# A change to a kernel

A Trainium2 kernel in raw Bass. Each change is traced through the code before it is run; then its result is given, and at the end why.

## The inputs

From the reference program:

~~~python
D_MODEL = 2048
BATCH = 1
SEQ = 512
DEPTH = 1
CHUNK = 64
MIX_WIDTH = D_MODEL
RET_WIDTH = MIX_WIDTH // 2
LRU_WIDTH = MIX_WIDTH - RET_WIDTH
RET_HEADS = 8
RET_HEAD_DIM = RET_WIDTH // RET_HEADS
LRU_BLOCKS = 8
LRU_BLOCK_DIM = LRU_WIDTH // LRU_BLOCKS
CONV_WIDTH = 4
LRU_C = 8.0
ROPE_BASE = 10000.0
PEER_HEADS = 8
PEER_QUERY_DIM = 256
PEER_HALF = PEER_QUERY_DIM // 2
N_KEYS = 128
N_EXPERTS = N_KEYS * N_KEYS
PEER_TOPK = 16
PEER_TOKEN_BLOCK = 128
IN_COLS = 4 * RET_WIDTH + 2 * LRU_WIDTH
DN_ALPHA = (2.0 * DEPTH) ** 0.25
DN_BETA = (8.0 * DEPTH) ** -0.25
LN_EPS = 1e-5
GN_EPS = 1e-6
kernel_name = "hybrid_retention_rglru_peer_deepnorm"
~~~

The reference program's inputs, by name, type and shape:

~~~text
x: float32 [1, 512, 2048]
positions: int32 [1, 512]
w_in: float32 [1, 2048, 6144]
w_out: float32 [1, 2048, 2048]
conv_w: float32 [1, 4, 1024]
conv_b: float32 [1, 1024]
w_ra: float32 [1, 8, 128, 128]
b_ra: float32 [1, 1024]
w_ri: float32 [1, 8, 128, 128]
b_ri: float32 [1, 1024]
lru_lambda: float32 [1, 1024]
ln1_g: float32 [1, 2048]
ln1_b: float32 [1, 2048]
w_pq: float32 [1, 2048, 2048]
sub_keys: float32 [1, 8, 2, 128, 128]
peer_u: float32 [1, 16384, 2048]
peer_v: float32 [1, 16384, 2048]
ln2_g: float32 [1, 2048]
ln2_b: float32 [1, 2048]
~~~

## The kernel

This version passes the check below. Parts that the changes do not touch are left out, as marked.

~~~python
from contextlib import ExitStack
import concourse.bass as bass
from concourse import mybir
F32 = mybir.dt.float32
I32 = mybir.dt.int32
U32 = mybir.dt.uint32
ALU = mybir.AluOpType
ACT = mybir.ActivationFunctionType
AX = mybir.AxisListType
P = 128
SEQ = 512
D = 2048
TT = SEQ // P
KT = D // P
HEADS = 8
CHUNK = 64
K = 16
NKEYS = 128
NW = 4
BANK = 512
COLS = 512
NG = 8
ALPHA = 2.0 ** 0.25
LN_EPS = 1e-5
GN_EPS = 1e-6
LRU_C = 8.0
NEG = -3.0e38
ROUND = 1.5 * 2.0 ** 23
U_VG, U_LRU, U_QK, U_OUT, U_PQ, U_END = 0, 16, 32, 48, 64, 80
def two_pi_parts():
    import math
    parts, rest = [], 2 * math.pi
    for n in range(4):
        step = 2.0 ** (-9 - 12 * n)
        part = float(int(rest / step)) * step if n < 3 else rest
        parts.append(part)
        rest -= part
    return parts
def build(nc, x_tok, x_t, positions, w_units, gate_w, chan, sub_t, ln1_t, ln_rows, peer_u, peer_v,
          ident_c, decay_c, freq_c, iota_c, out):
    ctx = ExitStack()
    with ctx:
        def sb(name, shape, dt=F32):
            return ctx.enter_context(nc.sbuf_tensor(name, shape, dt))
        def sem(name):
            return ctx.enter_context(nc.semaphore(name))
        big = sb("big", [P, KT * SEQ + 2 * NKEYS])
        vg = sb("vg", [P, TT, D])
        ring = sb("ring", [P, NG, D])
        h_tok = sb("h_tok", [P, TT, D])
        rows = sb("rows", [P, 2, D])
        work = sb("work", [P, 10 * BANK])
        mid = sb("mid", [P, 4 * BANK])
        ident = sb("ident", [P, P])
        iota = sb("iota", [P, K])
        chan_sb = sb("chan_sb", [P, 8, HEADS])
        c8 = sb("c8", [P, HEADS])
        small = sb("small", [P, 128])
        topk = sb("topk", [P, 200])
        gates = sb("gates", [P, 2, K])
        eidx = sb("eidx", [P, 2, K], U32)
        freq = sb("freq", [P, 1])
        ln1_col = sb("ln1_col", [P, 2, KT])
        xT = big[:, 0:KT * SEQ].rearrange("p (k t) -> p k t", k=KT)
        keys = big[:, :].rearrange("p (g n) -> p g n", n=2 * NKEYS)
        keys_by_unit = big[:, 0:KT * SEQ].rearrange("p (t m n) -> p t m n", t=TT, n=NKEYS)
        hT = vg[:, :, :].rearrange("p t d -> p (t d)").rearrange("p (k t) -> p k t", k=KT)
        mixT = ring[:, 0:4, :].rearrange("p s d -> p (s d)").rearrange("p (k t) -> p k t", k=KT)
        wslot = [ring[:, NG - NW + s, :] for s in range(NW)]
# ... lines 70 to 77 left out
        probs = work[:, 6 * BANK:10 * BANK].rearrange("p (i t) -> p i t", i=TT)
        normed = mid[:, 2 * BANK:3 * BANK].rearrange("p (c e) -> p c e", c=TT)
        qpT = [w[0], w[1]]
        diag = work[:, 0:4 * BANK].rearrange("p (j t) -> p j t", j=K)
        y_out = work[:, 4 * BANK:8 * BANK]
        s_cp, s_low = work[:, 4096:4352], work[:, 4352:4480]
        cand, cand_low = work[:, 4480:4736], work[:, 4736:4992]
        pick = mid[:, 0:256].rearrange("p (k j) -> p k j", j=K)
        pick2 = mid[:, 256:512].rearrange("p (k j) -> p k j", j=K)
        alpha_id = mid[:, 512:640]
        act_u = mid[:, 640:656]
        act_g = mid[:, 656:672]
        wgt = mid[:, 672:688]
        v1, v2 = topk[:, 0:16], topk[:, 16:32]
        i1, i2, ci = topk[:, 32:48].bitcast(U32), topk[:, 48:64].bitcast(U32), topk[:, 64:80].bitcast(U32)
        i1f, i2f = topk[:, 80:96], topk[:, 96:112]
        vs = topk[:, 112:128]
        c1, c2 = topk[:, 128:144].bitcast(U32), topk[:, 144:160].bitcast(U32)
        cf, e1 = topk[:, 160:176], topk[:, 176:192]
        ssum, rsum = topk[:, 192:193], topk[:, 193:194]
        stats = small[:, 0:96].rearrange("p (t c s) -> p t c s", t=TT, c=4)
        mv = small[:, 96:104].rearrange("p (t s) -> p t s", t=TT)
        sd, rstd = small[:, 104:108], small[:, 108:112]
# ... lines 101 to 103 left out
        psum = ctx.enter_context(nc.psum_tensor("psum", [P, 8, BANK], F32))
        def bank(n):
            return psum[:, n, :]
        x_landed = [sem(f"x_landed{n}") for n in range(4)]
        w_landed = [sem(f"w_landed{n}") for n in range(NW)]
        consts_landed = sem("consts_landed")
# ... lines 110 to 113 left out
        rows2_landed = sem("rows2_landed")
        sub_landed = sem("sub_landed")
        units_done = sem("units_done")
# ... lines 117 to 133 left out
        var_ready = sem("var_ready")
        sd_ready = sem("sd_ready")
# ... lines 136 to 140 left out
        ln1_normed = sem("ln1_normed")
        h_tr = sem("h_tr")
        h_copied = sem("h_copied")
        h_ready = sem("h_ready")
        qp_copied = sem("qp_copied")
        key_mm = sem("key_mm")
        keys_copied = sem("keys_copied")
        picked = sem("picked")
        exp_in = sem("exp_in")
        exp_out = sem("exp_out")
        g_landed = [sem(f"g_landed{n}") for n in range(NG)]
        slot_seen_free = sem("slot_seen_free")
        u_used = sem("u_used")
        v_used = sem("v_used")
        gelu_out = sem("gelu_out")
        diag_ready = sem("diag_ready")
        acc_read = sem("acc_read")
        y_ready = sem("y_ready")
        y_stored = sem("y_stored")
        y_free = sem("y_free")
        out_v = out.rearrange("b (t p) d -> (b t) p d", p=P)
        block = ctx.enter_context(nc.Block())
        @block.sync
        def _(sp):
            for s in range(NW):
                sp.dma_start(xT[:, 4 * s:4 * s + 4, :], x_t[s]).then_inc(x_landed[s], 16)
                sp.dma_start(wslot[s], w_units[s]).then_inc(w_landed[s], 16)
            with sp.Fori(1, U_END // NW) as r:
                for s in range(NW):
                    sp.wait_ge(units_done, NW * r + s + 1 - NW)
                    sp.dma_start(wslot[s], w_units[NW * r + s]).then_inc(w_landed[s], 16)
            sp.sem_inc(y_free, 1)
            with sp.Fori(0, TT) as t:
                sp.wait_ge(y_ready, t + 1)
                sp.dma_start(out_v[t], y_out).then_inc(y_stored, 16)
                sp.wait_ge(y_stored, 16 * (t + 1))
                sp.sem_inc(y_free, 1)
        @block.scalar
        def _(act):
            act.dma_start(chan_sb[:, :, :], chan).then_inc(consts_landed, 16)
            act.dma_start(freq[:, :], freq_c).then_inc(consts_landed, 16)
            act.dma_start(pos_i, positions.partition_broadcast(P)).then_inc(consts_landed, 16)
            act.dma_start(ident[:, :], ident_c).then_inc(consts_landed, 16)
            act.dma_start(iota[:, :], iota_c).then_inc(consts_landed, 16)
            act.dma_start(ln1_col[:, :, :], ln1_t).then_inc(consts_landed, 16)
            act.dma_start(decay, decay_c).then_inc(decay_landed, 16)
            act.dma_start(h_tok[:, :, :], x_tok).then_inc(tok_landed, 16)
            act.wait_ge(lam_ready, 1)
            act.activation(lam[2], lam[1], ACT.Exp, scale=-1.0).then_inc(lam_ready, 1)
# ... lines 190 to 230 left out
            def peer_q(n, p):
                act.wait_ge(units_done, U_PQ + n + 1)
                if not isinstance(n, int) or n >= 2:
                    act.wait_ge(key_mm, n - 1)
                act.activation(qpT[p], bank(p), ACT.Copy).then_inc(qp_copied, 1)
            def peer_s(n, p):
                act.wait_ge(key_mm, n + 1)
                act.activation(keys_by_unit[:, :, bass.ds(n, 1), :].rearrange("p t a n -> p t (a n)"),
                               bank(2 + p).rearrange("p (t n) -> p t n", t=TT),
                               ACT.Copy).then_inc(keys_copied, 1)
# ... lines 241 to 246 left out
                    peer_q(4 * r + m, m % 2)
                    peer_s(4 * r + m - 1, (m - 1) % 2)
            peer_s(15, 1)
            act.wait_ge(h_ready, 1)
            act.dma_start(rows[:, :, :], ln_rows[2:4].partition_broadcast(P)).then_inc(rows2_landed, 16)
            def softmax(g):
                act.wait_ge(exp_in, g + 1)
                act.activation(e1, cf, ACT.Exp, accum_out=ssum).then_inc(exp_out, 1)
            softmax(0)
            with act.Fori(0, TT) as t:
                with act.Fori(0, HEADS) as h:
                    act.wait_ge(u_used, (t * HEADS + h) * K + K)
                    act.activation(act_g, act_u, ACT.Gelu_apprx_tanh).then_inc(gelu_out, 1)
                    softmax(t * HEADS + h + 1)
                act.wait_ge(var_ready, HEADS + 2 + t)
                act.activation(sd[:, 0:1], sd[:, 0:1], ACT.Sqrt).then_inc(sd_ready, 1)
        @block.gpsimd
        def _(pool):
            for p in range(2):
                pool.dma_start(wgate[:, p, :, :], gate_w[p]).then_inc(gate_landed[p], 16)
            with pool.Fori(1, HEADS // 2) as r:
                for p in range(2):
                    pool.wait_ge(gates_mm, 2 * r + p - 1)
                    pool.dma_start(wgate[:, p, :, :], gate_w[2 * r + p]).then_inc(gate_landed[p], 16)
            def gather(slot, table, par, j):
                pool.sem_inc(slot_seen_free, 1)
                pool.indirect_dma_start(ring[:, slot, :], None, table,
                                        bass.IndirectOffsetOnAxis(eidx[:, par, j:j + 1], 0)
                                        ).then_inc(g_landed[slot], 16)
            with pool.Fori(0, TT * HEADS // 2) as r:
                for par in range(2):
                    g = 2 * r + par
                    pool.wait_ge(picked, g + 1)
                    for j in range(K):
                        s = j % NG
                        if j < NG:
                            pool.wait_ge(v_used, K * g + j + NG + 1)
                        else:
                            pool.wait_ge(u_used, K * g + j - NG + 1)
                        gather(s, peer_u, par, j)
                    for j in range(K):
                        s = j % NG
                        if j < NG:
                            pool.wait_ge(u_used, K * g + j + NG + 1)
                        else:
                            pool.wait_ge(v_used, K * g + K + j - NG + 1)
                        gather(s, peer_v, par, j)
        @block.vector
        def _(dve):
            dve.wait_ge(consts_landed, 16 * 6)
            lam_in = chan_sb[:, 7, :]
            dve.scalar_tensor_tensor(out=lam[1], in0=lam_in, scalar=-1.0, in1=lam_in, op0=ALU.mult, op1=ALU.max).then_inc(lam_ready, 1)
            dve.wait_ge(lam_ready, 2)
# ... lines 300 to 349 left out
            def conv(g, p):
                dve.wait_ge(units_done, U_LRU + 2 * g + 1)
                src = bank(4 * p)
                def tap(n):
                    return chan_sb[:, n, bass.ds(g, 1)]
                dve.tensor_scalar(xc[p], src, tap(3), tap(4), ALU.mult, ALU.add)
                for back in range(1, 4):
                    dve.drain()
                    last = dve.scalar_tensor_tensor(out=xc[p][:, back:SEQ], in0=src[:, 0:SEQ - back],
                                                    scalar=tap(3 - back), in1=xc[p][:, back:SEQ],
                                                    op0=ALU.mult, op1=ALU.add)
                last.then_inc(conv_done, 1)
# ... lines 362 to 389 left out
            def rotate(src, dst, done):
                dve.tensor_tensor(rot[0], src, cosT, ALU.mult)
                dve.tensor_tensor(rot[1][0:64], src[64:128], sinT[64:128], ALU.mult)
                dve.tensor_tensor(rot[1][64:128], src[0:64], sinT[0:64], ALU.mult)
                dve.drain()
                dve.tensor_tensor(dst, rot[0], rot[1], ALU.add).then_inc(done, 1)
                dve.drain()
            def rotate_q(h, p):
                dve.wait_ge(units_done, U_QK + 2 * h + 1)
                rotate(bank(p), qT[p], rot_q)
            def rotate_k(h, p):
                dve.wait_ge(units_done, U_QK + 2 * h + 2)
                rotate(bank(2 + p), kT[p], rot_k)
            def mask(h):
                for i in range(TT):
                    n = SEQ - P * i
                    dve.wait_ge(scores_mm, TT * h + i + 1)
                    dve.tensor_tensor(probs[:, i, 0:n], bank(4 + i % 2)[:, 0:n],
                                      decay[:, bass.ds(h, 1), 0:n].rearrange("p a t -> p (a t)"),
                                      ALU.mult).then_inc(masked, 1)
# ... lines 410 to 465 left out
            for t in range(TT):
                dve.tensor_scalar(h_tok[:, t, :], h_tok[:, t, :], mv[:, t, 0:1], rstd[:, t:t + 1],
                                  ALU.subtract, ALU.mult).then_inc(ln1_normed, 1)
            dve.wait_ge(rows_landed, 16)
            dve.wait_ge(h_tr, KT)
            for t in range(TT):
                dve.drain()
                dve.tensor_tensor(h_tok[:, t, :], h_tok[:, t, :], rows[:, 0, :], ALU.mult)
                dve.drain()
                last = dve.tensor_tensor(h_tok[:, t, :], h_tok[:, t, :], rows[:, 1, :], ALU.add)
            last.then_inc(h_ready, 1)
            def top16(vals, idx, src, low):
                dve.max(vals[:, 0:8], src)
                dve.drain()
                dve.max_index(idx[:, 0:8], vals[:, 0:8], src)
                dve.match_replace(low, vals[:, 0:8], src, NEG)
                dve.drain()
                dve.max(vals[:, 8:16], low)
                dve.drain()
                dve.max_index(idx[:, 8:16], vals[:, 8:16], low)
                dve.drain()
            def over_j(ap):
                return ap.rearrange("p (k a) -> p k a", a=1).broadcast_to([P, K, K])
            def over_k(ap):
                return ap.rearrange("p (a j) -> p a j", a=1).broadcast_to([P, K, K])
            def choose(g, par):
                dve.drain()
                dve.tensor_copy(s_cp, keys[:, bass.ds(g, 1), :].rearrange("p a n -> p (a n)"))
                dve.drain()
                top16(v1, i1, s_cp[:, 0:NKEYS], s_low)
                top16(v2, i2, s_cp[:, NKEYS:2 * NKEYS], s_low)
                dve.tensor_tensor(cand.rearrange("p (k j) -> p k j", j=K), over_j(v1), over_k(v2), ALU.add)
                dve.tensor_copy(i1f, i1)
                dve.tensor_copy(i2f, i2)
                dve.drain()
                top16(vs, ci, cand, cand_low)
                dve.tensor_scalar(c1, ci, 4, None, ALU.logical_shift_right)
                dve.tensor_scalar(c2, ci, 15, None, ALU.bitwise_and)
                dve.drain()
                dve.tensor_copy(cf, c1)
                dve.drain()
                dve.tensor_tensor(pick, over_j(cf), over_k(iota[:, :]), ALU.is_equal)
                dve.drain()
                dve.tensor_tensor(pick2, pick, over_k(i1f), ALU.mult)
                dve.drain()
                dve.tensor_reduce(e1, pick2, AX.X, ALU.add)
                dve.tensor_copy(cf, c2)
                dve.drain()
                dve.tensor_tensor(pick, over_j(cf), over_k(iota[:, :]), ALU.is_equal)
                dve.drain()
                dve.tensor_tensor(pick2, pick, over_k(i2f), ALU.mult)
                dve.drain()
                dve.tensor_reduce(cf, pick2, AX.X, ALU.add)
                dve.drain()
                dve.scalar_tensor_tensor(out=eidx[:, par, :], in0=e1, scalar=float(NKEYS), in1=cf,
                                         op0=ALU.mult, op1=ALU.add).then_inc(picked, 1)
                dve.drain()
                dve.tensor_scalar(cf, vs, vs[:, 0:1], None, ALU.subtract).then_inc(exp_in, 1)
                dve.wait_ge(exp_out, g + 1)
                dve.reciprocal(rsum, ssum)
                dve.drain()
                dve.tensor_scalar(gates[:, par, :], e1, rsum, None, ALU.mult)
                dve.drain()
            dve.wait_ge(keys_copied, 2 * HEADS)
            dve.tensor_scalar(alpha_id, ident[:, :], ALPHA, None, ALU.mult)
            dve.memset(keys[:, TT * HEADS, :], 0.0)
            dve.drain().then_inc(acc_read, 1)
            choose(0, 0)
            dve.wait_ge(rows2_landed, 16)
            with dve.Fori(0, TT) as t:
                with dve.Fori(0, HEADS // 2) as hp:
                    for par in range(2):
                        g = t * HEADS + 2 * hp + par
                        row = h_tok[:, bass.ds(t, 1), :].rearrange("p a d -> p (a d)")
                        for j in range(K):
                            s = j % NG
                            dve.wait_ge(g_landed[s], 16 * (4 * g + j // NG + 1))
                            dve.scalar_tensor_tensor(out=ring[:, s, :], in0=ring[:, s, :], scalar=1.0,
                                                     in1=row, op0=ALU.mult, op1=ALU.mult,
                                                     accum_out=act_u[:, j:j + 1]).then_inc(u_used, 1)
                        dve.wait_ge(gelu_out, g + 1)
                        dve.tensor_tensor(wgt, act_g, gates[:, par, :], ALU.mult)
                        dve.drain()
                        dve.wait_ge(v_used, K * g + K)
                        dve.tensor_tensor(diag, ident[:, :].rearrange("p (a t) -> p a t", a=1).broadcast_to([P, K, P]),
                                          wgt.rearrange("p (j a) -> p j a", a=1).broadcast_to([P, K, P]),
                                          ALU.mult).then_inc(diag_ready, 1)
                        choose(g + 1, 1 - par)
                dve.wait_ge(v_used, K * HEADS * (t + 1) + K)
                for c in range(4):
                    dve.bn_stats(stats[:, 0, c, :], bank(c))
                dve.drain()
                dve.bn_aggr(mv[:, 0, :], stats[:, 0, :, :])
                dve.drain()
                dve.tensor_scalar(sd[:, 0:1], mv[:, 0, 1:2], LN_EPS, None, ALU.add).then_inc(var_ready, 1)
                dve.wait_ge(sd_ready, HEADS + 2 + t)
                dve.reciprocal(rstd[:, 0:1], sd[:, 0:1])
                dve.drain()
                dve.wait_ge(y_free, t + 1)
                dve.tensor_scalar(y_out, psum[:, 0:4, :].rearrange("p a n -> p (a n)"), mv[:, 0, 0:1],
                                  rstd[:, 0:1], ALU.subtract, ALU.mult).then_inc(acc_read, 1)
                dve.drain()
                dve.tensor_tensor(y_out, y_out, rows[:, 0, :], ALU.mult)
                dve.drain()
                dve.tensor_tensor(y_out, y_out, rows[:, 1, :], ALU.add).then_inc(y_ready, 1)
        @block.tensor
        def _(pe):
            def stationary_unit(dst, slot, source, wait=None):
                wt = wslot[slot].rearrange("p (k n) -> p k n", n=P)
                for k in range(KT):
                    if wait is not None:
                        pe.wait_ge(wait, k + 1)
                    mm = pe.matmul(dst, wt[:, k, :], source[:, k, :], start=(k == 0), stop=(k == KT - 1))
                mm.then_inc(units_done, 1)
# ... lines 580 to 602 left out
            def lru_gates(g, p):
                pe.wait_ge(gate_landed[p], 8 * (g - p) + 16)
                pe.wait_ge(conv_done, g + 1)
                pe.matmul(bank(4 * p + 2), wgate[:, p, 0, :], xc[p], start=True, stop=True)
                pe.matmul(bank(4 * p + 3), wgate[:, p, 1, :], xc[p], start=True, stop=True).then_inc(gates_mm, 1)
            def lru_block(g, p, first):
                pe.wait_ge(w_landed[2 * p], 16 * (U_LRU // 4) + 8 * (g - p) + 16)
                if not first:
                    pe.wait_ge(lru_done, g - 1)
                stationary_unit(bank(4 * p), 2 * p, xT)
            def lru_block_gr(g, p):
                pe.wait_ge(w_landed[2 * p + 1], 16 * (U_LRU // 4) + 8 * (g - p) + 16)
                stationary_unit(bank(4 * p + 1), 2 * p + 1, xT)
# ... lines 616 to 628 left out
            def head_q(h, p, first):
                pe.wait_ge(w_landed[2 * p], 16 * (U_QK // 4) + 8 * (h - p) + 16)
                if not first:
                    pe.wait_ge(rot_q, h - 1)
                stationary_unit(bank(p), 2 * p, xT)
            def head_k(h, p, first):
                pe.wait_ge(w_landed[2 * p + 1], 16 * (U_QK // 4) + 8 * (h - p) + 16)
                if not first:
                    pe.wait_ge(rot_k, h - 1)
                stationary_unit(bank(2 + p), 2 * p + 1, xT)
            def scores(h, p, first=False):
                pe.wait_ge(rot_q, h + 1)
                pe.wait_ge(rot_k, h + 1)
                for i in range(TT):
                    if not (first and i < 2):
                        pe.wait_ge(masked, TT * h + i - 1)
                    pe.matmul(bank(4 + i % 2)[:, 0:SEQ - P * i], kT[p][:, P * i:P * i + P],
                              qT[p][:, P * i:SEQ], start=True, stop=True).then_inc(scores_mm, 1)
            def outputs(h, p):
                pe.wait_ge(masked, TT * (h + 1))
                for c in range(TT):
                    for i in range(c + 1):
                        mm = pe.matmul(bank(6 + p)[:, P * c:P * c + P], probs[:, i, P * (c - i):P * (c - i + 1)],
                                       vg[:, i, bass.ds(P * h, P)], start=(i == 0), stop=(i == c))
                mm.then_inc(o_mm, 1)
# ... lines 654 to 669 left out
            def turn_retention(q):
                if q != 2:
                    return
                for h in range(HEADS):
                    pe.wait_ge(ret_done, h + 1)
                    if h >= 3:
                        pe.wait_ge(ret_copied, h - 2)
                    for t in range(TT):
                        mm = pe.transpose(bank(4 + h % 3)[:, P * t:P * t + P],
                                          vg[:, t, 1024 + P * h:1024 + P * h + P], ident[:, :])
                    mm.then_inc(ret_tr, 1)
                pe.wait_ge(ret_copied, HEADS)
# ... lines 682 to 695 left out
            def queries(n, p, slot, r, first):
                pe.wait_ge(w_landed[slot], 16 * (U_PQ // 4 + r + 1))
                if not first:
                    pe.wait_ge(qp_copied, n - 1)
                stationary_unit(bank(p), slot, hT)
            def key_scores(n, p, first):
                pe.wait_ge(qp_copied, n + 1)
                if not first:
                    pe.wait_ge(keys_copied, n - 1)
                for t in range(TT):
                    mm = pe.matmul(bank(2 + p)[:, P * t:P * t + P], qpT[p][:, P * t:P * t + P],
                                   sub_sb[:, bass.ds(n, 1), :].rearrange("p a k -> p (a k)"),
                                   start=True, stop=True)
                mm.then_inc(key_mm, 1)
# ... lines 710 to 717 left out
                    queries(n, m % 2, m, r, False)
                    key_scores(n - 1, (m - 1) % 2, False)
            key_scores(15, 1, False)
            pe.sem_inc(v_used, K)
            with pe.Fori(0, TT) as t:
                pe.wait_ge(acc_read, t + 1)
                for c in range(4):
                    pe.matmul(bank(c), alpha_id, h_tok[:, bass.ds(t, 1), c * BANK:(c + 1) * BANK
                                                       ].rearrange("p a d -> p (a d)"),
                              start=True, stop=False, skip_group_check=True)
                with pe.Fori(0, HEADS) as h:
                    g = t * HEADS + h
                    pe.wait_ge(diag_ready, g + 1)
                    for j in range(K):
                        s = j % NG
                        pe.wait_ge(g_landed[s], 16 * (4 * g + 2 + j // NG + 1))
                        for c in range(4):
                            mm = pe.matmul(bank(c), diag[:, j, :], ring[:, s, c * BANK:(c + 1) * BANK],
                                           start=False, stop=True, skip_group_check=True)
                        mm.then_inc(v_used, 1)
_OUT_SHAPE = (1, SEQ, D)
def _constants():
    import numpy as np
    half = P // 2
    freq = (10000.0 ** (-(np.arange(half, dtype=np.float32)) / np.float32(half))).astype(np.float32)
    m = np.arange(P)[:, None]
    c = np.arange(SEQ)[None, :]
    same, later = c // CHUNK == m // CHUNK, c // CHUNK > m // CHUNK
    gap = np.where(same, np.abs(c - m), c - m).astype(np.float64)
    decay = np.zeros((P, HEADS, SEQ), np.float32)
    for h in range(HEADS):
        gamma = 1.0 - 2.0 ** (-5.0 - h)
        decay[:, h, :] = np.where(same | later, gamma ** np.maximum(gap, 0.0), 0.0) * P ** -0.5
    return {
        "ident_c": np.eye(P, dtype=np.float32),
        "decay_c": decay,
        "freq_c": np.concatenate([freq, freq])[:, None],
        "iota_c": np.tile(np.arange(K, dtype=np.float32), (P, 1)),
    }
def _stationary(wt, columns):
    return wt[:, columns].reshape(KT, P, -1, P).transpose(2, 1, 0, 3).reshape(-1, P, KT * P)
def _moving(wt, order):
    t = wt.reshape(KT, P, -1, COLS)[order]
    return t.reshape(4, 4, P, -1, COLS).transpose(3, 0, 2, 1, 4).reshape(-1, P, 4 * COLS)
def kernel(x, positions, w_in, w_out, conv_w, conv_b, w_ra, b_ra, w_ri, b_ri, lru_lambda,
# ... lines 763 to 767 left out
    def turns(a, b):
        return np.concatenate([np.r_[s + P * n:s + P * n + P] for n in range(HEADS) for s in (a, b)])
    natural = list(range(KT))
# ... lines 771 to 778 left out
        np.asarray(a)[0] for a in (conv_b, b_ra, b_ri, lru_lambda)]
    arrays = {
        "x_tok": np.ascontiguousarray(x.reshape(TT, P, D).transpose(1, 0, 2)),
        "x_t": np.ascontiguousarray(x.T.reshape(4, 4, P, SEQ).transpose(0, 2, 1, 3)),
        "positions": np.ascontiguousarray(positions),
        "w_units": np.ascontiguousarray(units),
        "gate_w": np.ascontiguousarray(np.stack([np.asarray(w_ra)[0], np.asarray(w_ri)[0]], 1)
                                       .transpose(0, 2, 1, 3)),
        "chan": np.ascontiguousarray(np.stack(per_channel).reshape(8, HEADS, P).transpose(2, 0, 1)),
        "sub_t": np.ascontiguousarray(np.asarray(sub_keys)[0].reshape(KT, NKEYS, P).transpose(2, 0, 1)),
# ... lines 789 to 796 left out
    aps = {n: nc.dram_tensor(n, a.shape, mybir.dt.from_np(a.dtype), kind="ExternalInput").ap()
           for n, a in arrays.items()}
    out = nc.dram_tensor("out", _OUT_SHAPE, F32, kind="ExternalOutput").ap()
    build(nc, out=out, **aps)
# ... lines 801 to 803 left out
~~~

## The check

Each version is built for the chip and then run in the instruction-level simulator with its race detector on. The run must end, and the outputs must be finite and agree with the reference within bounds. A version can fail by a data race, a semaphore race, a deadlock, NaN or inf, wrong values, a read of memory that it has not written, or a refusal by the build. The simulator fills memory that was never written with NaN and refuses most reads of bytes that still belong to an earlier tile. The race detector takes semaphore waits and drains, with what follows from them, as order. Queue order serves between TensorE's matmuls and transposes, except in the row-tile case below; on another engine it does not order a compute instruction's write after an earlier compute instruction's read, whatever the distance. It also counts as data races, when nothing orders them, two engines on one PSUM bank and 32-partition quadrant, reads included; two matmuls from different row tiles of one tiling mode into one bank and quadrant; and two Pool instructions in which different Q7 cores both read or both write the same 16 partitions, the cores being counted from each operand's start partition. A wait on an engine's compute instruction covers its earlier compute instructions. Most reads of SBUF or PSUM bytes last written under another tensor's name are refused, padding included.

## Change 1, to the kernel above

~~~diff
--- before.py
+++ after.py
@@ -20,13 +20,18 @@
 BANK = 512
 COLS = 512
 NG = 8
+NG1 = 4
+EXPERTS = NKEYS * NKEYS
+CHUNKS = EXPERTS // COLS
+DENSE = TT - 1
 ALPHA = 2.0 ** 0.25
 LN_EPS = 1e-5
 GN_EPS = 1e-6
 LRU_C = 8.0
 NEG = -3.0e38
 ROUND = 1.5 * 2.0 ** 23
-U_VG, U_LRU, U_QK, U_OUT, U_PQ, U_END = 0, 16, 32, 48, 64, 80
+U_VG, U_LRU, U_QK, U_OUT, U_PQ, U_PEER = 0, 16, 32, 48, 64, 80
+U_END = U_PEER + NW * CHUNKS
 def two_pi_parts():
     import math
     parts, rest = [], 2 * math.pi
@@ -36,8 +41,8 @@
         parts.append(part)
         rest -= part
     return parts
-def build(nc, x_tok, x_t, positions, w_units, gate_w, chan, sub_t, ln1_t, ln_rows, peer_u, peer_v,
-          ident_c, decay_c, freq_c, iota_c, out):
+def build(nc, x_tok, x_t, positions, w_units, u_units, gate_w, chan, sub_t, ln1_t, ln_rows, peer_u, peer_v,
+          ident_c, decay_c, freq_c, iota_c, base_c, out):
     ctx = ExitStack()
     with ctx:
         def sb(name, shape, dt=F32):
@@ -57,9 +62,8 @@
         c8 = sb("c8", [P, HEADS])
         small = sb("small", [P, 128])
         topk = sb("topk", [P, 200])
-        gates = sb("gates", [P, 2, K])
-        eidx = sb("eidx", [P, 2, K], U32)
         freq = sb("freq", [P, 1])
+        base = sb("base", [P, TT * HEADS + 1])
         ln1_col = sb("ln1_col", [P, 2, KT])
         xT = big[:, 0:KT * SEQ].rearrange("p (k t) -> p k t", k=KT)
         keys = big[:, :].rearrange("p (g n) -> p g n", n=2 * NKEYS)
@@ -78,16 +82,21 @@
         probs = work[:, 6 * BANK:10 * BANK].rearrange("p (i t) -> p i t", i=TT)
         normed = mid[:, 2 * BANK:3 * BANK].rearrange("p (c e) -> p c e", c=TT)
         qpT = [w[0], w[1]]
-        diag = work[:, 0:4 * BANK].rearrange("p (j t) -> p j t", j=K)
-        y_out = work[:, 4 * BANK:8 * BANK]
-        s_cp, s_low = work[:, 4096:4352], work[:, 4352:4480]
-        cand, cand_low = work[:, 4480:4736], work[:, 4736:4992]
+        score_st = work[:, 0:3072].rearrange("p (b t e) -> p b t e", b=2, t=DENSE)
+        s_cp, s_low = work[:, 3072:3328], work[:, 3328:3456]
+        cand, cand_low = work[:, 3456:3712], work[:, 3712:3968]
+        eidx = work[:, 3968:4496].bitcast(U32)
+        vidx = work[:, 4496:5024].bitcast(U32)
+        gates = mid[:, 768:1296]
+        acc0 = rows[:, 0, :]
+        rows2 = vg[:, 0:2, :]
         pick = mid[:, 0:256].rearrange("p (k j) -> p k j", j=K)
         pick2 = mid[:, 256:512].rearrange("p (k j) -> p k j", j=K)
-        alpha_id = mid[:, 512:640]
-        act_u = mid[:, 640:656]
-        act_g = mid[:, 656:672]
-        wgt = mid[:, 672:688]
+        act_u = mid[:, 512:544].rearrange("p (b j) -> p b j", b=2)
+        act_g = mid[:, 544:560]
+        wgt = mid[:, 560:576]
+        eidx_st = mid[:, 576:608].bitcast(U32).rearrange("p (b j) -> p b j", b=2)
+        vidx_st = mid[:, 608:640].bitcast(U32).rearrange("p (b j) -> p b j", b=2)
         v1, v2 = topk[:, 0:16], topk[:, 16:32]
         i1, i2, ci = topk[:, 32:48].bitcast(U32), topk[:, 48:64].bitcast(U32), topk[:, 64:80].bitcast(U32)
         i1f, i2f = topk[:, 80:96], topk[:, 96:112]
@@ -141,11 +150,9 @@
         ln1_normed = sem("ln1_normed")
         h_tr = sem("h_tr")
         h_copied = sem("h_copied")
-        h_ready = sem("h_ready")
         qp_copied = sem("qp_copied")
         key_mm = sem("key_mm")
         keys_copied = sem("keys_copied")
-        picked = sem("picked")
         exp_in = sem("exp_in")
         exp_out = sem("exp_out")
         g_landed = [sem(f"g_landed{n}") for n in range(NG)]
@@ -153,11 +160,16 @@
         u_used = sem("u_used")
         v_used = sem("v_used")
         gelu_out = sem("gelu_out")
-        diag_ready = sem("diag_ready")
-        acc_read = sem("acc_read")
+        score_bank_done = sem("score_bank_done")
+        score_copied = sem("score_copied")
+        score_stored = [sem("score_stored0"), sem("score_stored1")]
+        staged = sem("staged")
+        val_landed = [sem("val_landed0"), sem("val_landed1")]
+        wgt_ready = sem("wgt_ready")
         y_ready = sem("y_ready")
         y_stored = sem("y_stored")
-        y_free = sem("y_free")
+        products = nc.dram_tensor("products", (DENSE * P * EXPERTS, 1), F32, kind="Internal").ap()
+        products_v = products.rearrange("(t p e) a -> p t (e a)", t=DENSE, e=EXPERTS)
         out_v = out.rearrange("b (t p) d -> (b t) p d", p=P)
         block = ctx.enter_context(nc.Block())
         @block.sync
@@ -165,16 +177,21 @@
             for s in range(NW):
                 sp.dma_start(xT[:, 4 * s:4 * s + 4, :], x_t[s]).then_inc(x_landed[s], 16)
                 sp.dma_start(wslot[s], w_units[s]).then_inc(w_landed[s], 16)
-            with sp.Fori(1, U_END // NW) as r:
+            with sp.Fori(1, U_PEER // NW) as r:
                 for s in range(NW):
                     sp.wait_ge(units_done, NW * r + s + 1 - NW)
                     sp.dma_start(wslot[s], w_units[NW * r + s]).then_inc(w_landed[s], 16)
-            sp.sem_inc(y_free, 1)
-            with sp.Fori(0, TT) as t:
+            with sp.Fori(0, CHUNKS) as c:
+                for s in range(NW):
+                    sp.wait_ge(units_done, U_PEER + NW * c + s + 1 - NW)
+                    sp.dma_start(wslot[s], u_units[NW * c + s]).then_inc(w_landed[s], 16)
+            sp.wait_ge(y_ready, 1)
+            sp.dma_start(out_v[0], acc0).then_inc(y_stored, 16)
+            with sp.Fori(1, TT) as t:
                 sp.wait_ge(y_ready, t + 1)
-                sp.dma_start(out_v[t], y_out).then_inc(y_stored, 16)
-                sp.wait_ge(y_stored, 16 * (t + 1))
-                sp.sem_inc(y_free, 1)
+                sp.dma_start(out_v[t], h_tok[:, bass.ds(t, 1), :].rearrange("p a d -> p (a d)")
+                             ).then_inc(y_stored, 16)
+            sp.wait_ge(y_stored, 16 * TT)
         @block.scalar
         def _(act):
             act.dma_start(chan_sb[:, :, :], chan).then_inc(consts_landed, 16)
@@ -183,6 +200,7 @@
             act.dma_start(ident[:, :], ident_c).then_inc(consts_landed, 16)
             act.dma_start(iota[:, :], iota_c).then_inc(consts_landed, 16)
             act.dma_start(ln1_col[:, :, :], ln1_t).then_inc(consts_landed, 16)
+            act.dma_start(base[:, :], base_c).then_inc(consts_landed, 16)
             act.dma_start(decay, decay_c).then_inc(decay_landed, 16)
             act.dma_start(h_tok[:, :, :], x_tok).then_inc(tok_landed, 16)
             act.wait_ge(lam_ready, 1)
@@ -247,19 +265,47 @@
                     peer_q(4 * r + m, m % 2)
                     peer_s(4 * r + m - 1, (m - 1) % 2)
             peer_s(15, 1)
-            act.wait_ge(h_ready, 1)
-            act.dma_start(rows[:, :, :], ln_rows[2:4].partition_broadcast(P)).then_inc(rows2_landed, 16)
             def softmax(g):
                 act.wait_ge(exp_in, g + 1)
                 act.activation(e1, cf, ACT.Exp, accum_out=ssum).then_inc(exp_out, 1)
+            def chunk(c, b, first):
+                if not first:
+                    act.wait_ge(score_stored[b], 8 * (c - b))
+                for t in range(DENSE):
+                    act.wait_ge(score_bank_done, DENSE * c + t + 1)
+                    act.activation(score_st[:, b, t, :], bank(DENSE * b + t), ACT.Copy).then_inc(score_copied, 1)
+                act.wait_ge(score_copied, DENSE * (c + 1) + 2 * DENSE)
+                act.dma_start(products_v[:, :, bass.ds(c * COLS, COLS)], score_st[:, b, :, :]
+                              ).then_inc(score_stored[b], 16)
+            def sparse_group(h, first):
+                act.wait_ge(u_used, h * K + K)
+                act.activation(act_g, act_u[:, 0, :], ACT.Gelu_apprx_tanh).then_inc(gelu_out, 1)
+                softmax(4 * h + 1)
+                chunk(4 * h, 0, first)
+                chunk(4 * h + 1, 1, first)
+                for n in (2, 3, 4):
+                    softmax(4 * h + n)
+                chunk(4 * h + 2, 0, False)
+                chunk(4 * h + 3, 1, False)
+            act.sem_inc(score_copied, 2 * DENSE)
             softmax(0)
-            with act.Fori(0, TT) as t:
-                with act.Fori(0, HEADS) as h:
-                    act.wait_ge(u_used, (t * HEADS + h) * K + K)
-                    act.activation(act_g, act_u, ACT.Gelu_apprx_tanh).then_inc(gelu_out, 1)
-                    softmax(t * HEADS + h + 1)
+            sparse_group(0, True)
+            with act.Fori(1, HEADS) as h:
+                sparse_group(h, False)
+            act.wait_ge(units_done, U_END)
+            act.dma_start(rows2, ln_rows[2:4].partition_broadcast(P)).then_inc(rows2_landed, 16)
+            def ln2_sd(t):
                 act.wait_ge(var_ready, HEADS + 2 + t)
                 act.activation(sd[:, 0:1], sd[:, 0:1], ACT.Sqrt).then_inc(sd_ready, 1)
+            ln2_sd(0)
+            with act.Fori(1, TT) as t:
+                with act.Fori(0, HEADS // 2) as hp:
+                    for par in range(2):
+                        g = HEADS * t + 2 * hp + par
+                        act.wait_ge(val_landed[par], 16 * K * (4 * (t - 1) + hp + 1))
+                        act.wait_ge(wgt_ready, g)
+                        act.activation(act_g, act_u[:, par, :], ACT.Gelu_apprx_tanh).then_inc(gelu_out, 1)
+                ln2_sd(t)
         @block.gpsimd
         def _(pool):
             for p in range(2):
@@ -268,32 +314,40 @@
                 for p in range(2):
                     pool.wait_ge(gates_mm, 2 * r + p - 1)
                     pool.dma_start(wgate[:, p, :, :], gate_w[2 * r + p]).then_inc(gate_landed[p], 16)
-            def gather(slot, table, par, j):
+            def gather(dst, table, idx, landed):
                 pool.sem_inc(slot_seen_free, 1)
-                pool.indirect_dma_start(ring[:, slot, :], None, table,
-                                        bass.IndirectOffsetOnAxis(eidx[:, par, j:j + 1], 0)
-                                        ).then_inc(g_landed[slot], 16)
-            with pool.Fori(0, TT * HEADS // 2) as r:
+                pool.indirect_dma_start(dst, None, table, bass.IndirectOffsetOnAxis(idx, 0)
+                                        ).then_inc(landed, 16)
+            with pool.Fori(0, HEADS) as g:
+                pool.wait_ge(staged, g + 1)
+                for j in range(K):
+                    s = j % NG1
+                    if j >= NG1:
+                        pool.wait_ge(u_used, K * g + j - NG1 + 1)
+                    gather(ring[:, s, :], peer_u, eidx_st[:, 0, j:j + 1], g_landed[s])
+                for j in range(K):
+                    s = j % NG1
+                    if j < NG1:
+                        pool.wait_ge(u_used, K * g + K - NG1 + j + 1)
+                    else:
+                        pool.wait_ge(v_used, K * g + j - NG1 + 1)
+                    gather(ring[:, s, :], peer_v, eidx_st[:, 0, j:j + 1], g_landed[s])
+            for b in range(2):
+                pool.wait_ge(score_stored[b], 16 * CHUNKS // 2)
+            pool.wait_ge(units_done, U_END)
+            with pool.Fori(HEADS // 2, TT * HEADS // 2) as r:
                 for par in range(2):
                     g = 2 * r + par
-                    pool.wait_ge(picked, g + 1)
+                    pool.wait_ge(staged, g + 1)
+                    for j in range(K):
+                        gather(act_u[:, par, j:j + 1], products, vidx_st[:, par, j:j + 1], val_landed[par])
                     for j in range(K):
                         s = j % NG
-                        if j < NG:
-                            pool.wait_ge(v_used, K * g + j + NG + 1)
-                        else:
-                            pool.wait_ge(u_used, K * g + j - NG + 1)
-                        gather(s, peer_u, par, j)
-                    for j in range(K):
-                        s = j % NG
-                        if j < NG:
-                            pool.wait_ge(u_used, K * g + j + NG + 1)
-                        else:
-                            pool.wait_ge(v_used, K * g + K + j - NG + 1)
-                        gather(s, peer_v, par, j)
+                        pool.wait_ge(v_used, K * g + j - NG + 1)
+                        gather(ring[:, s, :], peer_v, eidx_st[:, par, j:j + 1], g_landed[s])
         @block.vector
         def _(dve):
-            dve.wait_ge(consts_landed, 16 * 6)
+            dve.wait_ge(consts_landed, 16 * 7)
             lam_in = chan_sb[:, 7, :]
             dve.scalar_tensor_tensor(out=lam[1], in0=lam_in, scalar=-1.0, in1=lam_in, op0=ALU.mult, op1=ALU.max).then_inc(lam_ready, 1)
             dve.wait_ge(lam_ready, 2)
@@ -472,8 +526,8 @@
                 dve.drain()
                 dve.tensor_tensor(h_tok[:, t, :], h_tok[:, t, :], rows[:, 0, :], ALU.mult)
                 dve.drain()
-                last = dve.tensor_tensor(h_tok[:, t, :], h_tok[:, t, :], rows[:, 1, :], ALU.add)
-            last.then_inc(h_ready, 1)
+                dve.tensor_tensor(h_tok[:, t, :], h_tok[:, t, :], rows[:, 1, :], ALU.add)
+            dve.drain()
             def top16(vals, idx, src, low):
                 dve.max(vals[:, 0:8], src)
                 dve.drain()
@@ -488,8 +542,7 @@
                 return ap.rearrange("p (k a) -> p k a", a=1).broadcast_to([P, K, K])
             def over_k(ap):
                 return ap.rearrange("p (a j) -> p a j", a=1).broadcast_to([P, K, K])
-            def choose(g, par):
-                dve.drain()
+            def choose(g):
                 dve.tensor_copy(s_cp, keys[:, bass.ds(g, 1), :].rearrange("p a n -> p (a n)"))
                 dve.drain()
                 top16(v1, i1, s_cp[:, 0:NKEYS], s_low)
@@ -517,57 +570,85 @@
                 dve.drain()
                 dve.tensor_reduce(cf, pick2, AX.X, ALU.add)
                 dve.drain()
-                dve.scalar_tensor_tensor(out=eidx[:, par, :], in0=e1, scalar=float(NKEYS), in1=cf,
-                                         op0=ALU.mult, op1=ALU.add).then_inc(picked, 1)
+                span = bass.ds(g * K, K)
+                dve.scalar_tensor_tensor(out=e1, in0=e1, scalar=float(NKEYS), in1=cf, op0=ALU.mult,
+                                         op1=ALU.add)
+                dve.drain()
+                dve.tensor_copy(eidx[:, span], e1)
+                dve.tensor_scalar(vidx[:, span], e1, base[:, bass.ds(g, 1)], None, ALU.add)
                 dve.drain()
                 dve.tensor_scalar(cf, vs, vs[:, 0:1], None, ALU.subtract).then_inc(exp_in, 1)
                 dve.wait_ge(exp_out, g + 1)
                 dve.reciprocal(rsum, ssum)
                 dve.drain()
-                dve.tensor_scalar(gates[:, par, :], e1, rsum, None, ALU.mult)
+                dve.tensor_scalar(gates[:, span], e1, rsum, None, ALU.mult)
                 dve.drain()
             dve.wait_ge(keys_copied, 2 * HEADS)
-            dve.tensor_scalar(alpha_id, ident[:, :], ALPHA, None, ALU.mult)
             dve.memset(keys[:, TT * HEADS, :], 0.0)
-            dve.drain().then_inc(acc_read, 1)
-            choose(0, 0)
+            dve.drain()
+            choose(0)
+            dve.tensor_scalar(acc0, h_tok[:, 0, :], ALPHA, None, ALU.mult)
+            dve.drain()
+            def stage(g, par):
+                dve.tensor_copy(vidx_st[:, par, :], vidx[:, bass.ds(g * K, K)])
+                dve.tensor_copy(eidx_st[:, par, :], eidx[:, bass.ds(g * K, K)])
+                dve.drain().then_inc(staged, 1)
+            def weigh(g):
+                dve.wait_ge(gelu_out, g + 1)
+                dve.tensor_tensor(wgt, act_g, gates[:, bass.ds(g * K, K)], ALU.mult).then_inc(wgt_ready, 1)
+                dve.wait_ge(wgt_ready, g + 1)
+            def add_rows(g, acc, slots, landed):
+                for j in range(K):
+                    s = j % slots
+                    dve.wait_ge(g_landed[s], landed(s, j // slots))
+                    if j:
+                        dve.wait_ge(v_used, K * g + j)
+                    dve.scalar_tensor_tensor(out=acc, in0=ring[:, s, :], scalar=wgt[:, j:j + 1], in1=acc,
+                                             op0=ALU.mult, op1=ALU.add).then_inc(v_used, 1)
+                dve.wait_ge(v_used, K * g + K)
+            def second_ln(t, acc):
+                for c in range(4):
+                    dve.bn_stats(stats[:, 0, c, :], acc[:, c * BANK:(c + 1) * BANK])
+                dve.drain()
+                dve.bn_aggr(mv[:, 0, :], stats[:, 0, :, :])
+                dve.drain()
+                dve.tensor_scalar(sd[:, 0:1], mv[:, 0, 1:2], LN_EPS, None, ALU.add).then_inc(var_ready, 1)
+                dve.wait_ge(sd_ready, HEADS + 2 + t)
+                dve.reciprocal(rstd[:, 0:1], sd[:, 0:1])
+                dve.drain()
+                dve.tensor_scalar(acc, acc, mv[:, 0, 0:1], rstd[:, 0:1], ALU.subtract, ALU.mult)
+                dve.drain()
+                dve.tensor_tensor(acc, acc, rows2[:, 0, :], ALU.mult)
+                dve.drain()
+                dve.tensor_tensor(acc, acc, rows2[:, 1, :], ALU.add).then_inc(y_ready, 1)
+            with dve.Fori(0, HEADS) as g:
+                stage(g, 0)
+                for j in range(K):
+                    s = j % NG1
+                    dve.wait_ge(g_landed[s], 16 * (8 * g + j // NG1 + 1))
+                    dve.scalar_tensor_tensor(out=ring[:, s, :], in0=ring[:, s, :], scalar=1.0,
+                                             in1=h_tok[:, 0, :], op0=ALU.mult, op1=ALU.mult,
+                                             accum_out=act_u[:, 0, j:j + 1]).then_inc(u_used, 1)
+                choose(4 * g + 1)
+                weigh(g)
+                add_rows(g, acc0, NG1, lambda s, n: 16 * (8 * g + 4 + n + 1))
+                for n in (2, 3, 4):
+                    choose(4 * g + n)
+            stage(HEADS, 0)
             dve.wait_ge(rows2_landed, 16)
-            with dve.Fori(0, TT) as t:
+            second_ln(0, acc0)
+            with dve.Fori(1, TT) as t:
+                acc = h_tok[:, bass.ds(t, 1), :].rearrange("p a d -> p (a d)")
+                dve.tensor_scalar(acc, acc, ALPHA, None, ALU.mult)
+                dve.drain()
                 with dve.Fori(0, HEADS // 2) as hp:
                     for par in range(2):
                         g = t * HEADS + 2 * hp + par
-                        row = h_tok[:, bass.ds(t, 1), :].rearrange("p a d -> p (a d)")
-                        for j in range(K):
-                            s = j % NG
-                            dve.wait_ge(g_landed[s], 16 * (4 * g + j // NG + 1))
-                            dve.scalar_tensor_tensor(out=ring[:, s, :], in0=ring[:, s, :], scalar=1.0,
-                                                     in1=row, op0=ALU.mult, op1=ALU.mult,
-                                                     accum_out=act_u[:, j:j + 1]).then_inc(u_used, 1)
-                        dve.wait_ge(gelu_out, g + 1)
-                        dve.tensor_tensor(wgt, act_g, gates[:, par, :], ALU.mult)
-                        dve.drain()
-                        dve.wait_ge(v_used, K * g + K)
-                        dve.tensor_tensor(diag, ident[:, :].rearrange("p (a t) -> p a t", a=1).broadcast_to([P, K, P]),
-                                          wgt.rearrange("p (j a) -> p j a", a=1).broadcast_to([P, K, P]),
-                                          ALU.mult).then_inc(diag_ready, 1)
-                        choose(g + 1, 1 - par)
-                dve.wait_ge(v_used, K * HEADS * (t + 1) + K)
-                for c in range(4):
-                    dve.bn_stats(stats[:, 0, c, :], bank(c))
-                dve.drain()
-                dve.bn_aggr(mv[:, 0, :], stats[:, 0, :, :])
-                dve.drain()
-                dve.tensor_scalar(sd[:, 0:1], mv[:, 0, 1:2], LN_EPS, None, ALU.add).then_inc(var_ready, 1)
-                dve.wait_ge(sd_ready, HEADS + 2 + t)
-                dve.reciprocal(rstd[:, 0:1], sd[:, 0:1])
-                dve.drain()
-                dve.wait_ge(y_free, t + 1)
-                dve.tensor_scalar(y_out, psum[:, 0:4, :].rearrange("p a n -> p (a n)"), mv[:, 0, 0:1],
-                                  rstd[:, 0:1], ALU.subtract, ALU.mult).then_inc(acc_read, 1)
-                dve.drain()
-                dve.tensor_tensor(y_out, y_out, rows[:, 0, :], ALU.mult)
-                dve.drain()
-                dve.tensor_tensor(y_out, y_out, rows[:, 1, :], ALU.add).then_inc(y_ready, 1)
+                        stage(g + 1, 1 - par)
+                        weigh(g)
+                        add_rows(g, acc, NG, lambda s, n: (16 * 8 * HEADS if s < NG1 else 0)
+                                 + 16 * (2 * (g - HEADS) + n + 1))
+                second_ln(t, acc)
         @block.tensor
         def _(pe):
             def stationary_unit(dst, slot, source, wait=None):
@@ -718,23 +799,25 @@
                     queries(n, m % 2, m, r, False)
                     key_scores(n - 1, (m - 1) % 2, False)
             key_scores(15, 1, False)
-            pe.sem_inc(v_used, K)
-            with pe.Fori(0, TT) as t:
-                pe.wait_ge(acc_read, t + 1)
-                for c in range(4):
-                    pe.matmul(bank(c), alpha_id, h_tok[:, bass.ds(t, 1), c * BANK:(c + 1) * BANK
-                                                       ].rearrange("p a d -> p (a d)"),
-                              start=True, stop=False, skip_group_check=True)
-                with pe.Fori(0, HEADS) as h:
-                    g = t * HEADS + h
-                    pe.wait_ge(diag_ready, g + 1)
-                    for j in range(K):
-                        s = j % NG
-                        pe.wait_ge(g_landed[s], 16 * (4 * g + 2 + j // NG + 1))
-                        for c in range(4):
-                            mm = pe.matmul(bank(c), diag[:, j, :], ring[:, s, c * BANK:(c + 1) * BANK],
-                                           start=False, stop=True, skip_group_check=True)
-                        mm.then_inc(v_used, 1)
+            pe.wait_ge(keys_copied, 2 * HEADS)
+            with pe.Fori(0, CHUNKS // 2) as r:
+                for b in range(2):
+                    c = 2 * r + b
+                    for q in range(4):
+                        pe.wait_ge(w_landed[q], 16 * (U_PEER // NW + c + 1))
+                        ut = wslot[q].rearrange("p (k n) -> p k n", n=COLS)
+                        for t in range(DENSE):
+                            if q == 0:
+                                pe.wait_ge(score_copied, DENSE * c + t + 1)
+                            for k in range(4):
+                                mm = pe.matmul(bank(DENSE * b + t), hT[:, 4 * q + k, P * (t + 1):P * (t + 2)],
+                                               ut[:, k, :], start=(q == 0 and k == 0), stop=(q == 3 and k == 3))
+                            if q == 3:
+                                mm.then_inc(score_bank_done, 1)
+                        if q < 3:
+                            mm.then_inc(units_done, 1)
+                        else:
+                            pe.drain().then_inc(units_done, 1)
 _OUT_SHAPE = (1, SEQ, D)
 def _constants():
     import numpy as np
@@ -752,6 +835,8 @@
         "ident_c": np.eye(P, dtype=np.float32),
         "decay_c": decay,
         "freq_c": np.concatenate([freq, freq])[:, None],
+        "base_c": ((np.clip(np.arange(TT * HEADS + 1) // HEADS - 1, 0, DENSE - 1) * P)[None, :]
+                   + np.arange(P)[:, None]).astype(np.float32) * EXPERTS,
         "iota_c": np.tile(np.arange(K, dtype=np.float32), (P, 1)),
     }
 def _stationary(wt, columns):
@@ -782,6 +867,7 @@
         "x_t": np.ascontiguousarray(x.T.reshape(4, 4, P, SEQ).transpose(0, 2, 1, 3)),
         "positions": np.ascontiguousarray(positions),
         "w_units": np.ascontiguousarray(units),
+        "u_units": np.ascontiguousarray(_moving(np.asarray(peer_u)[0].T, natural)),
         "gate_w": np.ascontiguousarray(np.stack([np.asarray(w_ra)[0], np.asarray(w_ri)[0]], 1)
                                        .transpose(0, 2, 1, 3)),
         "chan": np.ascontiguousarray(np.stack(per_channel).reshape(8, HEADS, P).transpose(2, 0, 1)),
~~~

### Trace

1. Hunks in order.
- Constants: `NG1 = 4`, `EXPERTS` = 16384, `CHUNKS` = 32, `DENSE` = 3, `U_END` = 208.
- `build` gains `u_units`, `base_c`; tensors `gates`, `eidx` go, `base` [128, 33] comes.
- Views: `score_st` work 0:3072, `s_cp`..`cand_low` 3072:3968, `eidx` 3968:4496, `vidx` 4496:5024; `gates` mid 768:1296; `act_u`, `act_g`, `wgt`, `eidx_st`, `vidx_st` mid 512:640; `acc0` = rows[:,0]; `rows2` = vg[:,0:2].
- Semaphores: `h_ready`, `picked`, `diag_ready`, `acc_read`, `y_free` removed; score, `staged`, `val_landed`, `wgt_ready` added; DRAM `products`.
- SP: 128 `u_units` loads into `wslot`; stores from `acc0` and `h_tok`.
- ACT: `base` load, `chunk`, `sparse_group`, `rows2` load, second gelu loop.
- Pool: groups 0..7 on slots 0..3; groups 8..31 gather `products` and `peer_v` on slots 0..7.
- DVE: `consts_landed` 112, `choose(g)`, `stage`, `weigh`, `add_rows`, `second_ln`.
- PE: dense scores in banks 0..5. Host: `base_c`, `u_units`.

2. Space and bounds. SBUF loses 256 B per partition and gains 132 B. `work` ends at 5024 of 5120. `eidx`, `vidx`, `gates` hold 528 = 33 × 16; the last `choose` is 4·7+4 = 32, span 512:528, `base` column 32 of 33. Seven DMAs increment `consts_landed`, matching `16 * 7`. The place of `sub_sb` and the earlier users of `mid` are left out; the printed PE reads of `sub_sb` precede `dve.wait_ge(keys_copied, 2 * HEADS)`, which precedes all new DVE writes.

3. Weight ring. SP at c=0 waits `units_done` 77..80, the four last query units; at c=31, s=3 it waits 204, the drain of chunk 30. Each slot had 20 loads, so chunk c lands at 16·(21+c), as PE waits. PE adds 4 per chunk (three matmuls, one `pe.drain()`), ending at 208. Pool writes slots 4..7 only after `pool.wait_ge(units_done, U_END)`; before that `NG1` keeps it on 0..3.

4. PSUM. Can PE overwrite a bank under an ACT read? `score_copied` starts at 6 by `act.sem_inc`. PE waits 3c+t+1: c=0,1 need 1..6; c=2, t=0 needs 7, the copy of chunk 0 bank 0; c=31, t=2 needs 96, copy 90, chunk 29 bank 5. The `sem_inc` is no completion signal for `peer_s`, but `pe.wait_ge(keys_copied, 2 * HEADS)` covers banks 2, 3, and `key_scores(15, ...)` waited `qp_copied` 16 for banks 0, 1; that wait on ACT also covers its earlier instructions. The Trainium skill, "PSUM — Partial Sum Buffer", says a first matmul clears the written-bits of its own bank only; each t has its own bank with `start` at q=0, k=0, so the three open groups stay apart. ACT reads a bank after `score_bank_done` 3c+t+1. DVE touches no PSUM here.

5. `score_st` and `products`. ACT waits its own copies (3(c+1)+6) before the DMA. Reuse: c=2, b=0 waits 16; c=3, b=1 waits 16; c=31 waits 240, each the total of stores issued so far on that semaphore. `qpT` under `score_st` was last read by `key_scores`, before any `score_bank_done`. Pool waits 256 on both halves, so all 32 column blocks of `products` are written before the first gather.

6. Values. `_moving(peer_u.T)` orders (chunk, q, p, k, col), so unit 4c+q, slice k is K-tile 4q+k, matching `hT[:, 4 * q + k, ...]`; bank t holds tokens of tile t+1. Flat index is (t·128+p)·16384+e; `base_c` for g=8 gives p·16384, for g=31 (256+p)·16384. Maximum 6,291,455 is under 2^24, where the Trainium skill, "VectorE: DVE Perf Modes", says integer operands stay exact. The writer of `hT` is left out; the queries read the same view.

7. Groups 0..7. Pool waits `staged` g+1, raised by a drain after `add_rows(g-1)` waited `v_used` 16g, so slots 0..3 are free for j<4. U gather j=4 waits `u_used` 16g+1 (slot 0 consumed); V gather j=0 waits 16g+13 (U j=12, slot 0); V j=4 waits `v_used` 16g+1. Eight landings per slot per group: DVE waits 16(8g+1..4), then 16(8g+5..8); total 1024 per slot. `eidx_st[:, 0]` is rewritten by `stage(g+1)` after all 32 landings were waited. `act_u[:, 0]` is rewritten after `weigh` waited `gelu_out`; `act_g` after `u_used`, whose increments follow `wgt_ready`.

8. Deadlock in that phase? ACT order: gelu h, softmax 4h+1, two chunks, softmax 4h+2..4h+4, two chunks. DVE order: 16 products, `choose(4g+1)`, `weigh`, `add_rows`, three `choose`. Both give 33 `exp_in`/`exp_out`. The chunks depend on PE and SP, which there wait only on ACT copies, `w_landed` and `units_done`. After the loop ACT loads `rows2` once `units_done` is 208 (last `hT` read), DVE waits `rows2_landed`, raises `var_ready` for `ln2_sd(0)`. No cycle forms.

9. Groups 8..31. `stage(8, 0)` makes `staged` 9, after `weigh(7)`. ACT waits `val_landed[0]` 256 at g=8, 3072 at g=30; the next 16 gathers on that parity need `staged` g+3, issued after `weigh(g+1)`, so no foreign increment fills the count and `act_u[:, par]` is free. `wgt_ready` g frees `act_g`. Pool V gather g=9, j=0 waits `v_used` 137 = group 8, j=8, slot 0; g=8, j=8 waits 129. DVE landing counts: slot 0 at g=8 1040, slot 4 16; g=31, n=1: 1792 and 768, two per group. `stage(g+1, 1-par)` overwrites index rows whose gathers of g−1 were waited through `gelu_out` and `g_landed`. `stage(32, 0)` reads columns written by `choose(32)`.

10. DVE neighbours. The leading drain of `choose` is gone: `s_cp` was last read before drains in the previous `choose`, and `choose(0)` follows the drain after the `memset`. `e1` in place, its two readers, and the `cf` write are separated by drains, and ACT rewrites `e1` after `exp_in`. The `acc` chain waits `v_used` K·g+j; `wgt` is rewritten after `v_used` K·g+K. `acc0` overwrites rows[:,0] after the drain that replaced `h_ready`. Each output tile has its own buffer, so the loss of `y_free` leaves no reuse; SP ends on `y_stored` 64.

11. Operands. All new DMAs are SBUF or DRAM, same dtype on both sides; the indirect ones come from Pool. `base[:, ds]` is an fp32 [128, 1] SBUF scalar. On a gather of one element per partition and on register budgets for the added waits the Trainium skill does not say; the printed lines show no violation.

12. Weighing. No step reached a race, a miscounted wait, a cycle or an unwritten read. The riskiest new access is the gather from `products` into `act_u[:, par]`, closed by `pool.wait_ge(score_stored[b], 16 * CHUNKS // 2)` and `pool.wait_ge(staged, g + 1)`. What remains is a possible refusal by the build over the points of step 11. The version is expected to pass.

Verdict before the run: it passes the check (chance of passing: 68 in 100).

### Result

The version passed the check.

## Why change 1 passed

A near version failed with a data race:

~~~text
PsumBankConflict: PSUM bank conflict (core 0): PE WRITE(psum) and the earlier Activation READ(psum) both use PSUM bank 2, partitions 0-31, and nothing orders them: the earlier instruction is Activation instruction #134 and engine PE is only synchronized with Activation instructions through #133.
Prior Instruction I-453 : ACT Activation out=[dt.float32@big_set:R[Activation_tmp_451][[8448, 128], [2048, 4], [1, 128]]] in=[dt.float32@psum_set+1024:[[4096, 128], [1, 512]], 0, 1, 0] func=ActivationFunctionType.Copy  update:S[keys_copied]++1
[cut]
~~~

From that version to this one:

~~~diff
--- before.py
+++ after.py
@@ -800,4 +800,5 @@
                     key_scores(n - 1, (m - 1) % 2, False)
             key_scores(15, 1, False)
+            pe.wait_ge(keys_copied, 2 * HEADS)
             with pe.Fori(0, CHUNKS // 2) as r:
                 for b in range(2):
~~~

The exposed place is the hand-over of PSUM banks from the query phase to the new dense score loop. `peer_s(n, p)` on ACT reads `bank(2 + p)`; the dense loop writes `bank(DENSE * b + t)`, so chunk 0 takes banks 0, 1, 2. Its only per-bank wait, `pe.wait_ge(score_copied, DENSE * c + t + 1)`, asks for 1..3 there, which `act.sem_inc(score_copied, 2 * DENSE)` meets without any copy having finished.

`key_scores(15, 1, False)` waits `keys_copied` 14 and `qp_copied` 16, and ACT issues `peer_s(14, 0)` after `peer_q(15, 1)`. The bank 2 read by `peer_s(14, 0)` is thus uncovered. It is likely I-453: `psum_set+1024` is bank 2, the output is `big_set`, the update is `keys_copied`. `pe.wait_ge(keys_copied, 2 * HEADS)` waits for all 16 copies and closes banks 2 and 3 (bank 3 not run).

The rule stands in the message and in the Trainium skill, "PSUM — Partial Sum Buffer": two engines on one bank and quadrant need semaphore order, else colliding reads return wrong data. In the original kernel `pe.wait_ge(acc_read, t + 1)` gave this order, since DVE raised `acc_read` after its own `keys_copied` wait; the change removed it. The pass was in the simulator; the chip was not run.

The trace in hindsight. Step 4 decided it: it refused to count `act.sem_inc` as completion and named `pe.wait_ge(keys_copied, 2 * HEADS)` as the cover for banks 2 and 3, the very line the near version lacked. Its counts hold on recount (7 at c=2, 96 at c=31). One detail of step 9 is wrong: `staged` g+3 comes from `stage(g+2, par)`, which the loop runs before `weigh(g+1)`, after `weigh(g)` and `add_rows(g)`; the `gelu_out` wait in `weigh(g)` already frees `act_u[:, par]`, so its conclusion stands. Steps 2 and 6 rested on left-out lines (`sub_sb`, the users of `mid`, the writer of `hT`), and step 8 on earlier `var_ready` counts not printed. The result settles these and the doubts of step 11 for the build and simulator. Step 12 ranked the `products` gather as riskiest; the near run points to the bank hand-over.

To carry over. When a change removes a TensorE wait and starts a new matmul phase on PSUM banks that an earlier phase read, check that the first write to each bank is ordered after its last reader by semaphore waits and drains, with what follows from them. A preset made by `sem_inc`, with no wait or drain between the last reader and it, does not give that order.
